# A change to a kernel

A Trainium2 kernel in Tile for eight cores. Each change is traced through the code before it is run; then its result is given, and at the end why.

## The inputs

From the reference program:

~~~python
D_MODEL = 1024
BATCH = 1
SEQ = 512
DEPTH = 2
N_MIXERS = 2
N_HEADS = 16
HEAD_DIM = D_MODEL // N_HEADS
Q_BLOCK = 128
SSM_GROUP = 16
N_GROUPS = D_MODEL // SSM_GROUP
STATE = 64
D_FF = ((8 * D_MODEL // 3 + 127) // 128) * 128
CONV_W = 3
N_ATTN = (DEPTH + 1) // 2
N_SSM = DEPTH // 2
EPS = 1e-6
DT_MIN = 1e-3
DT_MAX = 1e-1
kernel_name = "hybrid_stickbreak_s5_convffn_adaln"
_drawn_inputs = setup_float32
def setup_float32(seed: int = 0) -> dict:
    key = jax.random.key(0)
    ks = iter(jax.random.split(key, 40))
    nrm = lambda shape, std: jax.random.normal(next(ks), shape, jnp.float32) * std
    D, G, P, H, F = D_MODEL, N_GROUPS, STATE, SSM_GROUP, D_FF
    n_idx = jnp.arange(P, dtype=jnp.float32)
    inp = {}
    inp["x"] = nrm((BATCH, SEQ, D), 1.0)
    inp["c"] = nrm((BATCH, D), 1.0)
    inp["norm_mix"] = 1.0 + nrm((DEPTH, D), 0.02)
    inp["norm_ffn"] = 1.0 + nrm((DEPTH, D), 0.02)
    inp["w_mod"] = nrm((DEPTH, D, 6 * D), 0.5 * D ** -0.5)
    inp["b_mod"] = nrm((DEPTH, 6 * D), 0.02)
    inp["w_qkv"] = nrm((N_ATTN, D, 3 * D), D ** -0.5)
    inp["w_o_attn"] = nrm((N_ATTN, D, D), D ** -0.5)
    inp["w_in_ssm"] = nrm((N_SSM, D, D), D ** -0.5)
    inp["a_re"] = -0.5 + nrm((N_SSM, G, P), 0.01)
    inp["a_im"] = math.pi * n_idx + nrm((N_SSM, G, P), 0.01)
    inp["log_dt"] = jax.random.uniform(next(ks), (N_SSM, G), jnp.float32,
                                       math.log(DT_MIN), math.log(DT_MAX))
    inp["b_re"] = nrm((N_SSM, G, P, H), (2 * H) ** -0.5)
    inp["b_im"] = nrm((N_SSM, G, P, H), (2 * H) ** -0.5)
    inp["c_re"] = nrm((N_SSM, G, H, P), (2 * P) ** -0.5 * 4.0)
    inp["c_im"] = nrm((N_SSM, G, H, P), (2 * P) ** -0.5 * 4.0)
    inp["d_skip"] = nrm((N_SSM, D), 1.0)
    inp["w_glu"] = nrm((N_SSM, D, D), D ** -0.5)
    inp["b_glu"] = nrm((N_SSM, D), 0.02)
    inp["w_o_ssm"] = nrm((N_SSM, D, D), D ** -0.5)
    inp["w_up"] = nrm((DEPTH, D, 2 * F), D ** -0.5)
    inp["conv_w"] = nrm((DEPTH, CONV_W, 2 * F), CONV_W ** -0.5)
    inp["conv_b"] = nrm((DEPTH, 2 * F), 0.02)
    inp["w_down"] = nrm((DEPTH, F, D), F ** -0.5)
    inp["norm_out"] = 1.0 + nrm((D,), 0.02)
    inp["w_fin"] = nrm((D, 2 * D), 0.5 * D ** -0.5)
    inp["b_fin"] = nrm((2 * D,), 0.02)
    return inp
def setup_float32(seed=0):
    import zlib
    import numpy as np
    out = dict(_drawn_inputs(seed))
    spreads = {}
    factors = {'norm_mix': 8.0,
     'norm_ffn': 7.087,
     'a_re': 64.0,
     'b_im': 2.688,
     'c_im': 2.677,
     'b_glu': 64.0,
     'conv_b': 7.45,
     'norm_out': 8.333,
     'b_re': 2.978,
     'c_re': 2.949,
     'b_fin': 2.902}
    for name, (base, spread) in spreads.items():
        noise = np.random.default_rng([zlib.crc32(name.encode()), seed]).standard_normal(out[name].shape)
        drawn = base * np.exp(spread * noise) if base else spread * noise
        out[name] = __import__('jax').numpy.asarray(drawn.astype(out[name].dtype))
    for name, factor in factors.items():
        out[name] = (out[name] * factor).astype(out[name].dtype)
    return out
def setup_inputs():
    return {k: jnp.asarray(v).astype(jnp.bfloat16) for k, v in setup_float32(0).items()}
~~~

## The kernel

This version passes the check below. Parts that the changes do not touch are left out, as marked.

~~~python
import contextlib
import math
import concourse.bass as bass
from concourse import mybir
F32 = mybir.dt.float32
BF16 = mybir.dt.bfloat16
I32 = mybir.dt.int32
ALU = mybir.AluOpType
ACTF = mybir.ActivationFunctionType
AX = mybir.AxisListType
CORES = ("core_a", "core_b", "hbm")
GROUPS = [list(range(8))]
EPS = 1e-6
MAGIC = 12582912.0
FT = (128, 128, 96)
HT = 256
def input_shard_spec():
    return {
        "c": (None, CORES),
        "w_mod": (None, CORES, None),
        "w_fin": (CORES, None),
        "w_o_attn": (None, None, CORES),
        "w_in_ssm": (None, None, CORES),
        "w_glu": (None, None, CORES),
        "w_o_ssm": (None, None, CORES),
        "b_glu": (None, CORES),
        "d_skip": (None, CORES),
# ... lines 28 to 36 left out
def kernel(tc, ins, outs):
    nc = tc.nc
    out = outs[0]
    pid = nc.partition_id()
    V, A, G, S = nc.vector, nc.scalar, nc.gpsimd, nc.sync
    def mm(o, l, r, start=True, stop=True, **kw):
        nc.tensor.matmul(o, l, r, start=start, stop=stop, **kw)
    def mma(o, l, r, start=False):
        nc.tensor.matmul(o, l, r, start=start, stop=True, skip_group_check=True)
    with contextlib.ExitStack() as es:
        cp = es.enter_context(tc.sbuf_pool(name="const", bufs=1))
# ... lines 48 to 52 left out
        def ps(shape=(128, 512), dt=F32):
            return pp.tile(list(shape), dt, name="ps", tag="ps")
        def psb(shape=(128, 512), dt=F32):
            return pb.tile(list(shape), dt, name="psb", tag="psb")
        def zt(shape=(128, 2, 512)):
            return pz.tile(list(shape), F32, name="zt", tag="zt")
        def ct(shape, dt, name):
            return cp.tile(list(shape), dt, name=name)
        def wt(shape, dt, name, bufs=2):
            return wp.tile(list(shape), dt, name=name, tag=name, bufs=bufs)
        def e5(shape, dt, name):
            return cp.tile(list(shape), dt, name=name, tag="e5", bufs=4)
        def s4(shape, dt, name):
            return wp.tile(list(shape), dt, name=name, tag="s4", bufs=3)
        def sst(shape, dt, name):
            return wp.tile(list(shape), dt, name=name, tag="sst", bufs=4)
        def gat():
            return gpool.tile([128, 8, 260], BF16, name="gat", tag="gat")
        def exchange(dst, src, stream, **kw):
            with tc.collective(replica_groups=GROUPS, shared_outs=[dst], sems=1, stream=stream) as cc:
                inc = cc.remote_dma_broadcast_einops(dst, src, remote_sem=cc.sems[0], **kw)
                cc.wait_inc(cc.sems[0], inc, acquire=[dst])
        def allgather(dst, src, stream):
            exchange(dst, src, stream, repeat="R p f -> S p R f")
        def alltoall(dst, src, stream):
            exchange(dst, src, stream, rearrange="R p S f -> S p R f")
        c_nat = ct([128, 1], BF16, "c_nat")
        S.dma_start(out=c_nat[:], in_=ins["c"].rearrange("o p -> p o"))
        wm = [None, None]
        wm[0] = cp.tile([128, 6144], BF16, name="wm0", tag="w12", bufs=2)
        S.dma_start(out=wm[0][:, 0:2048], in_=ins["w_mod"][0][:, 0:2048])
        x_nat = [e5([128, 2, 1024], BF16, f"x_nat{h}") for h in range(2)]
        def load_x(h):
            S.dma_start(out=x_nat[h][:],
                        in_=ins["x"][0].rearrange("(t p) d -> p t d", p=128)[:, 2 * h:2 * h + 2, :])
        load_x(0)
        w_qkv = cp.tile([128, 8, 3, 128], BF16, name="w_qkv", tag="w6", bufs=2)
        wqv = ins["w_qkv"][0].rearrange("(k p) c -> p k c", p=128)
        def load_qkv(i):
            S.dma_start(out=w_qkv[:, :, i, :], in_=wqv[:, :, bass.ds(pid * 128 + 1024 * i, 128)])
# ... lines 93 to 96 left out
        A.dma_start(out=bnat[:], in_=ins["b_mod"].rearrange("l (t p) -> (l t) p", p=128))
        A.dma_start(out=vecs[0:16, :], in_=ins["norm_mix"].rearrange("l (k p) -> (l k) p", p=128))
        A.dma_start(out=vecs[16:32, :], in_=ins["norm_ffn"].rearrange("l (k p) -> (l k) p", p=128))
        idf = ct([128, 128], F32, "idf")
        G.memset(idf[:], 0.0)
        G.affine_select(out=idf[:], in_=idf[:], compare_op=ALU.not_equal, fill=1.0, base=0,
                        pattern=[[-1, 128]], channel_multiplier=1)
        idb = ct([128, 128], BF16, "idb")
# ... lines 105 to 110 left out
        G.affine_select(out=ntri[:], in_=nones[:], compare_op=ALU.is_gt, fill=0.0, base=0,
                        pattern=[[-1, 128]], channel_multiplier=1)
        msk = ct([128, 128], BF16, "msk")
        G.affine_select(out=msk[:], in_=ones[:], compare_op=ALU.is_gt, fill=0.0, base=0,
                        pattern=[[1, 128]], channel_multiplier=-1)
# ... lines 116 to 123 left out
        ldt = ct([4, 2], BF16, "ldt")
        vec1 = ct([34, 128], BF16, "vec1")
        G.dma_start(out=ldt[:], in_=ins["log_dt"][0].rearrange("(p g) -> p g", g=2))
        G.dma_start(out=vec1[10:14, :], in_=ins["a_re"][0].rearrange("(p g) s -> p (g s)", g=2))
        G.dma_start(out=vec1[14:18, :], in_=ins["a_im"][0].rearrange("(p g) s -> p (g s)", g=2))
# ... lines 129 to 136 left out
        def gemv(segs, nt, name, stream, alloc):
            p = alloc([128, nt, 2])
            T = 0
            for (w, n) in segs:
                for i in range(n):
                    mm(p[:, T, :], w[:, 128 * i:128 * i + 128], c2[:])
                    T += 1
            m = ct([128, nt], F32, name)
            V.tensor_reduce(m[:], p[:], AX.X, ALU.add)
            gates[name] = m
            r = wt([128, 8, 64], F32, "modr", bufs=1)
            allgather(r[:, :, 0:nt], m[:], stream)
            M = ct([128, nt], F32, name + "g")
            gates[name + "r"] = V.tensor_reduce(M[:], r[:, :, 0:nt].rearrange("p r t -> p t r"), AX.X, ALU.add)
            return M
        gates = {}
        def after(t, g):
            V.tensor_copy(t, g[0:1, 0:1])
        MA = gemv([(wm[0][:, 0:2048], 16)], 16, "mA", "M", ps)
        after(w_qkv[0:1, 0, 2, 0:1], gates["mA"])
        load_qkv(2)
        b_nat = [ct([128, 4, 16], BF16, f"b_nat{i}") for i in range(2)]
        c_natm = [ct([128, 2, 64], BF16, f"c_natm{i}") for i in range(2)]
        cwn = ct([8, 2, 352], BF16, "cwn")
        for gv in range(2):
# ... lines 162 to 169 left out
        G.dma_start(out=vec1[0:8, :], in_=ins["norm_out"].rearrange("(k p) -> k p", p=128))
        G.dma_start(out=vec1[8:9, :], in_=ins["b_glu"][:, :])
        G.dma_start(out=vec1[9:10, :], in_=ins["d_skip"][:, :])
        G.dma_start(out=vec1[18:34, :], in_=ins["b_fin"].rearrange("(t p) -> t p", p=128))
        after(x_nat[1][0:1, 0, 0:1], gates["mA"])
        load_x(1)
        after(wm[0][0:1, 2048:2049], MA)
        S.dma_start(out=wm[0][:, 2048:6144], in_=ins["w_mod"][0][:, 2048:6144])
        wsq = {nm: ct([128, 8, 128], BF16, nm) for nm in ("w_o_attn", "w_in_ssm", "w_glu", "w_o_ssm")}
        w_up, w_down = [None, None], [None, None]
        def load_sq(nm):
            after(wsq[nm][0:1, 0, 0:1], MA)
            S.dma_start(out=wsq[nm][:], in_=ins[nm][0].rearrange("(k p) c -> p k c", p=128))
        def load_ffn(l, g):
            w_up[l] = cp.tile([128, 8, 2, 352], BF16, name=f"w_up{l}", tag="w12", bufs=2)
            w_down[l] = cp.tile([128, 3, 1024], BF16, name=f"w_down{l}", tag="w6", bufs=2)
            for gv in range(2):
                after(w_up[l][0:1, 0, gv, 0:1], g)
                S.dma_start(out=w_up[l][:, :, gv, :],
                            in_=ins["w_up"][l].rearrange("(k p) c -> p k c", p=128)[:, :, bass.ds(pid * 352 + 2816 * gv, 352)])
            after(w_down[l][0:1, 0, 0:1], g)
            S.dma_start(out=w_down[l][:, 0:2, :], in_=ins["w_down"][l][0:256, :].rearrange("(k p) c -> p k c", p=128))
            after(w_down[l][0:1, 2, 0:1], g)
            S.dma_start(out=w_down[l][0:96, 2, :], in_=ins["w_down"][l][256:352, :])
        load_sq("w_o_attn")
        load_ffn(0, MA)
        wm[1] = cp.tile([128, 6144], BF16, name="wm1", tag="w12", bufs=2)
        wfin = ct([128, 2048], BF16, "wfin")
        def tvec(src, n, name):
            p = psb([128, n], BF16)
            nc.tensor.transpose(p[:], src[:], idb[0:n, 0:n])
            o = ct([128, n], F32, name)
            V.tensor_copy(o[:], p[:])
            return o
        vT = tvec(vecs, 32, "vT")
        bT = tvec(bnat, 96, "bT")
        def rstd(ss, n, name):
            v = wt([128, n], F32, "rv")
            V.tensor_scalar(v[:], ss, 1.0 / 1024, EPS, ALU.mult, ALU.add)
            y = wt([128, n], F32, "ry")
            sh = wt([128, n], I32, "rsh")
            V.tensor_scalar(sh[:], v[:].bitcast(I32), 1, None, ALU.logical_shift_right)
            V.tensor_tensor(y[:].bitcast(I32), rmag[:, 0:n], sh[:], ALU.subtract)
            V.tensor_scalar(v[:], v[:], -0.5, None, ALU.mult)
            t = wt([128, n], F32, "rt")
# ... lines 215 to 219 left out
        def rbc(r):
# ... lines 221 to 228 left out
            R = wt([128, HT], F32, "Rb", bufs=3)
# ... lines 230 to 234 left out
        def xprep(h):
            for k2 in range(4):
                tp = ps([128, 2, HT], BF16)
                for k in range(2):
                    for t in range(2):
                        nc.tensor.transpose(tp[:, k, 128 * t:128 * t + 128],
                                            x_nat[h][:, t, 128 * (2 * k2 + k):128 * (2 * k2 + k) + 128], idb[:])
                V.tensor_copy(xT[h][:, 2 * k2:2 * k2 + 2, :], tp[:])
            ss0 = wt([128, 2], F32, "ss0")
            for t in range(2):
                sj = wt([128, 1024], BF16, "sqj", bufs=1)
                A.activation(sj[:], x_nat[h][:, t, :], ACTF.Square, accum_out=ss0[:, t:t + 1])
            r = rstd(ss0[:], 2, "r0")
            r0[h] = ct([128, 2], F32, f"r0{h}")
            V.tensor_copy(r0[h][:], r[:])
            R0[h] = rbc(r0[h])
        def own(v, name):
            o = ct([128, 1], F32, name)
            V.tensor_copy(o[:], v[:, bass.ds(pid, 1)])
            return o
        def modvec(M, t0, b0, name):
            o = ct([128, 8], F32, name)
            b = bT[:, b0:b0 + 8] if b0 < 96 else vT1[:, b0 - 78:b0 - 70]
            V.tensor_tensor(o[:], M[:, t0:t0 + 8], b, ALU.add)
            return o
        def scalevec(M, t0, b0, g, name):
            o = modvec(M, t0, b0, name)
            V.scalar_tensor_tensor(o[:], o[:], 1.0, g, ALU.add, ALU.mult)
            return o
        def bfvec(v, name):
            o = ct([128, 8], BF16, name)
            V.tensor_copy(o[:], v[:])
            return o
        s0 = scalevec(MA, 8, 8, vT[:, 0:8], "s0")
        sh0 = bfvec(modvec(MA, 0, 0, "sh0f32"), "sh0")
        xprep(0)
        wq2 = [e5([128, 4, 2, 256], BF16, f"wq2{i}") for i in range(2)]
        wv1 = ct([128, 8, 128], BF16, "wv1")
        for k in range(8):
            src = w_qkv[:, k, 0:2, :].rearrange("p a c -> p (a c)")
            A.activation(wq2[k // 4][:, k % 4, 0, :], src, ACTF.Copy, scale=s0[:, k:k + 1])
            V.scalar_tensor_tensor(wq2[k // 4][:, k % 4, 1, :], src, s0[:, k:k + 1], wq2[k // 4][:, k % 4, 0, :], ALU.mult, ALU.subtract)
            V.tensor_scalar(wv1[:, k, :], w_qkv[:, k, 2, :], s0[:, k:k + 1], None, ALU.mult)
        qk = [[ct([128, 2, HT], BF16, f"qk{h}{i}") for i in range(2)] for h in range(2)]
        vb = [ct([128, 2, 128], BF16, f"vb{h}") for h in range(2)]
        shp = ps([128, 132])
        for i in range(2):
            for k in range(8):
                mm(shp[:, 128 + i:129 + i], w_qkv[:, k, i, :], sh0[:, k:k + 1], start=(k == 0), stop=(k == 7))
        for k in range(8):
            mm(shp[:, 0:128], sh0[:, k:k + 1].broadcast_to([128, 128]), w_qkv[:, k, 2, :], start=(k == 0), stop=(k == 7))
        shv = ct([128, 130], F32, "shv")
        V.tensor_copy(shv[:], shp[:, 0:130])
        with tc.issue_after(gates["mAr"].ins):
            xprep(1)
        def qkv(h):
            qp = zt([128, 2, 512])
            for k in range(8):
                for i in range(2):
                    for hl in range(2):
                        mm(qp[:, i, 0:HT], wq2[k // 4][:, k % 4, hl, 128 * i:128 * i + 128], xT[h][:, k, :],
                           start=(k == 0 and hl == 0), stop=(k == 7 and hl == 1))
            vp = ps([128, 2, 128])
            for t in range(2):
                for k in range(8):
                    mm(vp[:, t, :], xT[h][:, k, 128 * t:128 * t + 128], wv1[:, k, :], start=(k == 0), stop=(k == 7))
            t_ = wt([128, 2, HT], F32, "qkt", bufs=1)
            V.tensor_tensor(t_[:], qp[:, :, 0:HT], R0[h][:].unsqueeze(1).broadcast_to([128, 2, HT]), ALU.mult)
            for i in (1, 0):
                b = shv[:, 128 + i:129 + i]
                A.activation(qk[h][i][:, 0, :], t_[:, i, :], ACTF.Identity, bias=b)
                V.scalar_tensor_tensor(qk[h][i][:, 1, :], t_[:, i, :], b, qk[h][i][:, 0, :], ALU.add, ALU.subtract)
            for t in range(2):
                V.scalar_tensor_tensor(vb[h][:, t, :], vp[:, t, :], r0[h][:, t:t + 1], shv[:, 0:128], ALU.mult, ALU.add)
        with tc.issue_after(gates["mAr"].ins):
            cwT = ct([128, 3, 2, 8], F32, "cwT")
            for i, n in enumerate(FT):
                cpt = psb([128, 2, 8], BF16)
                for gv in range(2):
                    nc.tensor.transpose(cpt[0:n, gv, :], cwn[:, gv, 128 * i:128 * i + n], idb[0:8, 0:8])
                V.tensor_copy(cwT[0:n, i, :, :], cpt[0:n, :, :])
            wsum = ct([128, 3, 2, 2], F32, "wsum")
            for i, n in enumerate(FT):
                V.tensor_reduce(wsum[0:n, i, :, :], cwT[0:n, i, :, 0:6].rearrange("p g (l t) -> p g l t", t=3), AX.X, ALU.add)
        def conv_diag(l):
            diag = e5([128, 3, 2, 3, 128], BF16, f"f{l}_diag")
            for i, n in enumerate(FT):
                for gv in range(2):
                    for tp_ in range(3):
                        sc = cwT[0:n, i, gv, 3 * l + tp_:3 * l + tp_ + 1]
                        if l == 0:
                            G.tensor_scalar(diag[0:n, i, gv, tp_, 0:n], idb[0:n, 0:n], sc, None, ALU.mult)
                        else:
                            A.activation(diag[0:n, i, gv, tp_, 0:n], idb[0:n, 0:n], ACTF.Copy, scale=sc)
            return diag
        def scores(h, kh):
            diag = h == kh
            z = zt()
            wd = 384 if diag else 512
            for hd in range(2):
                hs = slice(64 * hd, 64 * hd + 64)
                for kk in range(2):
                    q0 = 128 if (diag and kk == 1) else 0
                    for n, (a, b) in enumerate(((0, 0), (1, 0), (0, 1))):
                        mma(z[:, hd, 256 * kk:256 * kk + HT - q0], qk[kh][1][hs, a, 128 * kk:128 * kk + 128],
                            qk[h][0][hs, b, q0:HT], start=(kk == 0 and n == 0))
            sp = s4([128, 2, 512], F32, "sp")
            A.activation(sp[:, :, 0:wd], z[:, :, 0:wd], ACTF.Softplus, scale=0.125)
            sb = wt([128, 2, 512], BF16, "spb", bufs=3)
            if diag:
                V.tensor_tensor(sb[:].rearrange("p h (b c) -> p h b c", b=2)[:, :, :, 0:128],
                                sp[:].rearrange("p h (b c) -> p h b c", b=2)[:, :, :, 0:128],
                                msk[:].unsqueeze(1).unsqueeze(1).broadcast_to([128, 2, 2, 128]), ALU.mult)
                V.tensor_copy(sb[:, :, 128:256], sp[:, :, 128:256])
            else:
                V.tensor_copy(sb[:, :, 0:wd], sp[:, :, 0:wd])
            return z, sp, sb, wd, diag
        def weights(grp, later):
            z, sp, sb, wd, diag = grp
            for hd in range(2):
                hi = slice(256, 384) if diag else slice(256, 512)
                c1 = slice(128, 256) if diag else slice(0, 256)
                mma(z[:, hd, hi], ntri[:], sb[:, hd, hi])
                mma(z[:, hd, 0:256], ntri[:], sb[:, hd, 0:256])
                mma(z[:, hd, c1], nones[:], sb[:, hd, hi])
                for lsb in later:
                    for kk in range(2):
                        mma(z[:, hd, 256 * kk:256 * kk + 256], nones[:], lsb[:, hd, 0:256])
                        mma(z[:, hd, 256 * kk + 128:256 * kk + 256], nones[:], lsb[:, hd, 256:384])
            V.scalar_tensor_tensor(sp[:, :, 0:wd], z[:, :, 0:wd], 0.125, sp[:, :, 0:wd], ALU.mult, ALU.subtract)
            w = wt([128, 2, 512], BF16, "wexp")
            A.activation(w[:, :, 0:wd], sp[:, :, 0:wd], ACTF.Exp)
            if diag:
                wv = w[:].rearrange("p h (b c) -> p h b c", b=2)[:, :, :, 0:128]
                V.tensor_tensor(wv, wv, msk[:].unsqueeze(1).unsqueeze(1).broadcast_to([128, 2, 2, 128]), ALU.mult)
            return w
        def pv(o, w, kh, diag, first):
            for hd in range(2):
                hs = slice(64 * hd, 64 * hd + 64)
                mma(o[hs, 0:HT], vb[kh][:, 0, hs], w[:, hd, 0:256], start=first)
                if diag:
                    mma(o[hs, 128:HT], vb[kh][:, 1, hs], w[:, hd, 256:384])
                else:
                    mma(o[hs, 0:HT], vb[kh][:, 1, hs], w[:, hd, 256:512])
        streams = ("A", "B")
        o_all = []
        def o_send(h, o):
            oT = wt([128, HT], BF16, "oT")
            A.activation(oT[:], o[:], ACTF.Copy)
            g = gat()
            allgather(g[:, :, 0:HT], oT[:], streams[h])
            o_all.append(g)
        diag0 = conv_diag(0)
        qkv(0)
        gA = scores(0, 0)
        wA = weights(gA, [])
        oA = ps([128, HT])
        pv(oA, wA, 0, True, True)
        o_send(0, oA)
        with tc.issue_after(gates["mAr"].ins):
            vT1 = tvec(vec1, 34, "vT1")
            ldx = ct([4, 128], BF16, "ldx")
            V.tensor_copy(ldx[:].rearrange("p (g s) -> p g s", g=2), ldt[:].unsqueeze(2).broadcast_to([4, 2, 64]))
            lps = psb([128, 4], BF16)
            nc.tensor.transpose(lps[:], ldx[:], idb[0:4, 0:4])
            dt = ct([128, 4], F32, "dt")
            A.activation(dt[:], lps[:], ACTF.Exp)
            are, aim = vT1[:, 10:14], vT1[:, 14:18]
            la = ct([128, 4], F32, "la")
            V.tensor_tensor(la[:], are, dt[:], ALU.mult)
            y1 = ct([128, 4], F32, "y1")
            V.scalar_tensor_tensor(y1[:], aim, 1.0 / (2 * math.pi), dt[:], ALU.mult, ALU.mult)
            def frac(dst, src, tmp):
                V.tensor_scalar(tmp, src, MAGIC, MAGIC, ALU.add, ALU.subtract)
                V.tensor_tensor(dst, src, tmp, ALU.subtract)
            tmp4 = ct([128, 4], F32, "tmp4")
            frac(y1[:], y1[:], tmp4[:])
            y8 = ct([128, 4], F32, "y8")
            V.tensor_scalar(y8[:], y1[:], 8.0, None, ALU.mult)
            frac(y8[:], y8[:], tmp4[:])
            ang = sst([128, 2, 4, 73], F32, "ang")
            V.tensor_tensor(ang[:, 0, :, 0:9], y1[:].unsqueeze(2).broadcast_to([128, 4, 9]),
                            cidx[:, 0:9].unsqueeze(1).broadcast_to([128, 4, 9]), ALU.mult)
            V.tensor_tensor(ang[:, 0, :, 9:73], y8[:].unsqueeze(2).broadcast_to([128, 4, 64]),
                            cidx[:].unsqueeze(1).broadcast_to([128, 4, 64]), ALU.mult)
            V.tensor_scalar(ang[:, 1, :, :], ang[:, 0, :, :], 0.25, None, ALU.add)
            angt = sst([128, 2, 4, 73], F32, "angt")
            frac(ang[:], ang[:], angt[:])
            trig = angt
            A.activation(trig[:], ang[:], ACTF.Sin, scale=2 * math.pi * (1 - 1e-6))
            mag = ct([128, 4, 9], F32, "mag")
            V.tensor_tensor(mag[:], la[:].unsqueeze(2).broadcast_to([128, 4, 9]),
                            cidx[:, 0:9].unsqueeze(1).broadcast_to([128, 4, 9]), ALU.mult)
            A.activation(mag[:], mag[:], ACTF.Exp)
            ar = ct([128, 4, 9], F32, "ar")
            ai = ct([128, 4, 9], F32, "ai")
            V.tensor_tensor(ar[:], mag[:], trig[:, 1, :, 0:9], ALU.mult)
            V.tensor_tensor(ai[:], mag[:], trig[:, 0, :, 0:9], ALU.mult)
            rcos = ct([128, 4, 2, 64], F32, "rcos")
            rsin = ct([128, 4, 2, 64], F32, "rsin")
            dec = ct([128, 4, 2, 32], F32, "dec")
            for ri in range(2):
                V.tensor_copy(rcos[:, :, ri, :], trig[:, 1, :, 9:73])
                V.tensor_scalar(rsin[:, :, ri, :], trig[:, 0, :, 9:73], (1.0 if ri == 0 else -1.0), None, ALU.mult)
                V.tensor_copy(dec[:, :, ri, :], mag[:, :, 8:9].broadcast_to([128, 4, 32]))
            V.memset(dec[:, :, :, 0:1], 0.0)
            fr = ct([128, 4], F32, "fr")
            fi = ct([128, 4], F32, "fi")
            den = ct([128, 4], F32, "den")
            am1 = ct([128, 4], F32, "am1")
            V.tensor_scalar(am1[:], ar[:, :, 1], -1.0, None, ALU.add)
            V.tensor_tensor(den[:], are, are, ALU.mult)
            V.tensor_tensor(tmp4[:], aim, aim, ALU.mult)
            V.tensor_tensor(den[:], den[:], tmp4[:], ALU.add)
            V.reciprocal(den[:], den[:])
            V.tensor_tensor(fr[:], am1[:], are, ALU.mult)
            V.tensor_tensor(tmp4[:], ai[:, :, 1], aim, ALU.mult)
            V.tensor_tensor(fr[:], fr[:], tmp4[:], ALU.add)
            V.tensor_tensor(fr[:], fr[:], den[:], ALU.mult)
            V.tensor_tensor(fi[:], ai[:, :, 1], are, ALU.mult)
            V.tensor_tensor(tmp4[:], am1[:], aim, ALU.mult)
            V.tensor_tensor(fi[:], fi[:], tmp4[:], ALU.subtract)
            V.tensor_tensor(fi[:], fi[:], den[:], ALU.mult)
            bb = [ct([128, 4, 16], F32, f"bb{i}") for i in range(2)]
            bt = ct([128, 4, 16], F32, "bt")
            frb = fr[:].unsqueeze(2).broadcast_to([128, 4, 16])
            fib = fi[:].unsqueeze(2).broadcast_to([128, 4, 16])
            V.tensor_tensor(bb[0][:], b_nat[0][:], frb, ALU.mult)
            V.tensor_tensor(bt[:], b_nat[1][:], fib, ALU.mult)
            V.tensor_tensor(bb[0][:], bb[0][:], bt[:], ALU.subtract)
            V.tensor_tensor(bb[1][:], b_nat[1][:], frb, ALU.mult)
            V.tensor_tensor(bt[:], b_nat[0][:], fib, ALU.mult)
            V.tensor_tensor(bb[1][:], bb[1][:], bt[:], ALU.add)
            cc_ = [ct([128, 4, 16], F32, f"cc{i}") for i in range(2)]
            cpadb = ct([128, 2, 4, 32], BF16, "cpadb")
            for i in range(2):
                cps2 = psb([128, 4, 2, 16], BF16)
                nc.tensor.transpose(cps2[:].rearrange("p a b c -> p (a b c)"), c_natm[i][:].rearrange("p a b -> p (a b)"), idb[:])
                V.scalar_tensor_tensor(cpadb[:, i, :, :].rearrange("p a (b c) -> p a b c", b=2), cps2[:],
                                       (1.0 if i == 0 else -1.0), mk2[:], ALU.mult, ALU.mult)
                for g in range(2):
                    V.tensor_copy(cc_[i][64 * g:64 * g + 64, :, :], cps2[64 * g:64 * g + 64, :, g, :])
        qkv(1)
        MB = gemv([(wm[0][:, 2048:6144], 32)], 32, "mB", "M", psb)
        after(wm[1][0:1, 0:1], gates["mB"])
        S.dma_start(out=wm[1][:], in_=ins["w_mod"][1])
        after(wfin[0:1, 0:1], gates["mB"])
        S.dma_start(out=wfin[:], in_=ins["w_fin"][:, :])
        for nm in ("w_in_ssm", "w_glu", "w_o_ssm"):
            load_sq(nm)
        gB1 = scores(1, 1)
        gB0 = scores(1, 0)
        wB1 = weights(gB1, [])
        oB = ps([128, HT])
        pv(oB, wB1, 1, True, True)
        wB0 = weights(gB0, [gB1[2]])
        pv(oB, wB0, 0, False, False)
        o_send(1, oB)
        g10 = own(modvec(MB, 0, 16, "g10a"), "g10")
        s0f = own(scalevec(MB, 16, 32, vT[:, 16:24], "s0fa"), "s0f")
        sh0f = bfvec(modvec(MB, 8, 24, "sh0fa"), "sh0f")
        g20 = own(modvec(MB, 24, 40, "g20a"), "g20")
        def proj_own(w, src):
            p = ps([128, HT])
            for k in range(8):
                mm(p[:], w[:, k, :], src[:, k, 0:HT], start=(k == 0), stop=(k == 7))
            return p
        def sumsq(x, pay):
            sq = wt([128, HT], BF16, "sq")
            A.activation(sq[:], x[:], ACTF.Square)
            sp_ = ps([128, 2])
            for t in range(2):
                mm(sp_[:, t:t + 1], sq[:, 128 * t:128 * t + 128], ones[:, 0:1])
            V.tensor_copy(pay[:, HT:HT + 4].bitcast(F32), sp_[:])
        def gather_norm(pay, h):
            allp = gat()
            allgather(allp[:].bitcast(I32), pay[:].bitcast(I32), streams[h])
            ssr = wt([128, 2], F32, "ssr")
            V.tensor_reduce(ssr[:], allp[:, :, HT:HT + 4].bitcast(F32).rearrange("p r t -> p t r"), AX.X, ALU.add)
            return allp, rstd(ssr[:], 2, "r")
        def norm_send(x, s, h):
            pay = wt([128, HT + 4], BF16, "pay")
            V.tensor_scalar(pay[:, 0:HT], x[:], s[:, 0:1], None, ALU.mult)
            sumsq(x, pay)
            return gather_norm(pay, h)
        def ffn_prep(l, shv_, name, diag):
            bias = ct([128, 3, 2], F32, name + "_bias")
            pad = ct([128, 3, 2], F32, name + "_pad")
            for i, n in enumerate(FT):
                pq = psb([128, 2])
                for gv in range(2):
                    for k in range(8):
                        mm(pq[0:n, gv:gv + 1], w_up[l][:, k, gv, 128 * i:128 * i + n], shv_[:, k:k + 1],
                           start=(k == 0), stop=(k == 7))
                V.tensor_scalar(pad[0:n, i, :], pq[0:n, :], -1.0, None, ALU.mult)
                for gv in range(2):
                    V.scalar_tensor_tensor(bias[0:n, i, gv:gv + 1], pq[0:n, gv:gv + 1], wsum[0:n, i, gv, l:l + 1],
                                           cwT[0:n, i, gv, 6 + l:7 + l], ALU.mult, ALU.add)
            return diag, bias, pad
        halo = {}
        def ffn(l, ns, prep, h):
# ... lines 536 to 538 left out
            R = None
            us = []
            def up(i):
# ... lines 542 to 547 left out
                if R is None:
                    R = rbc(r)
# ... lines 550 to 557 left out
            def conv(i):
                n = FT[i]
                p = ps([128, 2, HT])
                for gv in range(2):
                    for tp_ in range(3):
                        mm(p[0:n, gv, :], diag[0:n, i, gv, tp_, 0:n], us[i][0:n, gv, tp_:tp_ + HT], start=(tp_ == 0), stop=(tp_ == 2))
                sg = wt([128, HT], F32, "sg")
                A.activation(sg[0:n, :], p[0:n, 0, :], ACTF.Silu, bias=bias[0:n, i, 0:1])
                V.scalar_tensor_tensor(act[0:n, i, :], p[0:n, 1, :], bias[0:n, i, 1:2], sg[0:n, :], ALU.add, ALU.mult)
# ... lines 567 to 585 left out
            alltoall(drecv[:, :, 0:HT], dsend[:], streams[h])
            return drecv
        def ffn_end(drecv, x, g2):
            p = ps([128, HT])
            for k in range(8):
                mm(p[:], idb[:], drecv[:, k, 0:HT], start=(k == 0), stop=(k == 7))
            xn = wt([128, HT], F32, "xres", bufs=6)
            V.scalar_tensor_tensor(xn[:], p[:], g2[:, 0:1], x[:], ALU.mult, ALU.add)
            return xn
        x1, ns = [], []
        for h in range(2):
# ... lines 597 to 599 left out
            x = wt([128, HT], F32, "xres", bufs=6)
            V.scalar_tensor_tensor(x[:], yp[:], g10[:, 0:1], xown[:], ALU.mult, ALU.add)
            x1.append(x)
            ns.append(norm_send(x, s0f, h))
        aB = e5([128, 2, 8, 4, 2, 16], BF16, "aB")
        CA = e5([128, 2, 8, 4, 2, 16], BF16, "CA")
        sh4 = [128, 8, 4, 16]
        for (dst, m, n0, neg) in ((aB, bb, 0, False), (CA, cc_, 1, True)):
            arb = ar[:, :, n0:n0 + 8].rearrange("p a n -> p n a").unsqueeze(3).broadcast_to(sh4)
            aib = ai[:, :, n0:n0 + 8].rearrange("p a n -> p n a").unsqueeze(3).broadcast_to(sh4)
            m0b = m[0][:].unsqueeze(1).broadcast_to(sh4)
            m1b = m[1][:].unsqueeze(1).broadcast_to(sh4)
            for ri in range(2):
                ta, tb = sst(sh4, F32, "ta"), sst(sh4, F32, "tb")
                V.tensor_tensor(ta[:], arb, (m0b, m1b)[ri], ALU.mult)
                V.tensor_tensor(tb[:], aib, (m1b, m0b)[ri], ALU.mult)
                if ri == 0:
                    V.tensor_tensor(ta[:], ta[:], tb[:], ALU.subtract)
                elif neg:
                    V.scalar_tensor_tensor(ta[:], ta[:], -1.0, tb[:], ALU.mult, ALU.subtract)
                else:
                    V.tensor_tensor(ta[:], ta[:], tb[:], ALU.add)
                for g in range(2):
                    A.activation(dst[:, ri, :, :, g, :].rearrange("p n a h -> p (n a) h"),
                                 ta[:].rearrange("p n a h -> p (n a) h"), ACTF.Copy, scale=mk2[:, 0, g, 0:1])
        aBv = aB[:].rearrange("p r n a g h -> p r n (a g h)")
        CAv = CA[:].rearrange("p r n a g h -> p r n (a g h)")
        vB = e5([128, 8, 2, 128], BF16, "vB")
        for j2 in range(4):
            tp = psb([128, 4, 128], BF16)
            for a in range(2):
                for ri in range(2):
                    nc.tensor.transpose(tp[:, a * 2 + ri, :], aBv[:, ri, 7 - (2 * j2 + a), :], idb[:])
            A.activation(vB[:, 2 * j2:2 * j2 + 2, :, :].rearrange("p a b c -> p (a b c)"),
                         tp[:].rearrange("p a c -> p (a c)"), ACTF.Copy)
        Kbd = ct([128, 8, 128], BF16, "Kbd")
        G.memset(Kbd[:], 0.0)
        kps = psb([128, 8, 32])
        for tau in range(8):
            for p in range(4):
                for ri in range(2):
                    mm(kps[32 * p:32 * p + 32, tau, :], aBv[:, ri, tau, 32 * p:32 * p + 32], cpadb[:, ri, p, :],
                       start=(ri == 0), stop=(ri == 1), skip_group_check=True)
        for p in range(4):
            V.tensor_copy(Kbd[32 * p:32 * p + 32, :, 32 * p:32 * p + 32], kps[32 * p:32 * p + 32, :, :])
        V.scalar_tensor_tensor(Kbd[:, 0, :], idf[:], vT1[:, 9:10], Kbd[:, 0, :], ALU.mult, ALU.add)
        prep0 = ffn_prep(0, sh0f, "f0", diag0)
        dr = [ffn(0, ns[h], prep0, h) for h in range(2)]
        M1 = gemv([(wm[1], 48), (wfin, 16)], 64, "m1", "M", psb)
        s1 = own(scalevec(M1, 8, 56, vT[:, 8:16], "s1a"), "s1")
        sh1 = bfvec(modvec(M1, 0, 48, "sh1a"), "sh1")
        g11 = own(modvec(M1, 16, 64, "g11a"), "g11")
        V.tensor_scalar(g11[:], g11[:], 0.5, None, ALU.mult)
        s1f = own(scalevec(M1, 32, 80, vT[:, 24:32], "s1fa"), "s1f")
        sh1f = bfvec(modvec(M1, 24, 72, "sh1fa"), "sh1f")
        g21 = own(modvec(M1, 40, 88, "g21a"), "g21")
        sf = own(scalevec(M1, 56, 104, vT1[:, 0:8], "sfa"), "sf")
        shf = modvec(M1, 48, 96, "shf")
        bgl = ct([128, 1], F32, "bgl")
        V.tensor_scalar(bgl[:], vT1[:, 8:9], 0.5, None, ALU.mult)
        load_ffn(1, g20)
        x2, ns = [], []
        for h in range(2):
            x2.append(ffn_end(dr[h], x1[h], g20))
            ns.append(norm_send(x2[h], s1, h))
        sup = psb([128, 1])
        for k in range(8):
            mm(sup[:], wsq["w_in_ssm"][:, k, :], sh1[:, k:k + 1], start=(k == 0), stop=(k == 7))
# ... lines 668 to 670 left out
        def ssm(h):
            hall, r = ns[h]
            up_ = proj_own(wsq["w_in_ssm"], hall)
            R = rbc(r)
# ... lines 675 to 702 left out
            Z = wt([128, 4, 2, 32], F32, "Z")
# ... lines 704 to 707 left out
                V.tensor_copy(Sb[:, :, :, 0:1], prev["S"][:, :, :, 32:33])
# ... lines 709 to 724 left out
        def glu(h, zb, z_all):
            gp = proj_own(wsq["w_glu"], z_all)
            th = wt([128, HT], F32, "th")
            A.activation(th[:], gp[:], ACTF.Tanh, bias=bgl[:, 0:1], scale=0.5)
            gb = wt([128, HT], BF16, "gb")
            V.scalar_tensor_tensor(gb[:], th[:], 1.0, zb[:], ALU.add, ALU.mult)
            g_all = gat()
            allgather(g_all[:, :, 0:HT], gb[:], streams[h])
            return g_all
        def ssm_out(h, g_all):
            yp2 = proj_own(wsq["w_o_ssm"], g_all)
            x3 = wt([128, HT], F32, "xres", bufs=6)
            V.scalar_tensor_tensor(x3[:].rearrange("p (c j) -> p c j", j=8), yp2[:].rearrange("p (j c) -> p c j", j=8), g11[:, 0:1],
                                   x2[h][:].rearrange("p (c j) -> p c j", j=8), ALU.mult, ALU.add)
            return x3
# ... lines 740 to 775 left out
~~~

## The check

Each version is built for the chip and then run in the instruction-level simulator with its race detector on. The run must end, and the outputs must be finite and agree with the reference within bounds. A version can fail by a data race, a semaphore race, a deadlock, NaN or inf, wrong values, a read of memory that it has not written, or a refusal by the build. The simulator fills memory that was never written with NaN and refuses most reads of bytes that still belong to an earlier tile. Tile gives a tile its slot at its first write; tiles of one tag take their slots in the order in which the code first writes them, while other ready work may be reordered; a deadlock over slots is found when the kernel is built.

## Change 1, to the kernel above

~~~diff
--- before.py
+++ after.py
@@ -40,7 +40,7 @@
     pid = nc.partition_id()
     V, A, G, S = nc.vector, nc.scalar, nc.gpsimd, nc.sync
     def mm(o, l, r, start=True, stop=True, **kw):
-        nc.tensor.matmul(o, l, r, start=start, stop=stop, **kw)
+        return nc.tensor.matmul(o, l, r, start=start, stop=stop, **kw)
     def mma(o, l, r, start=False):
         nc.tensor.matmul(o, l, r, start=start, stop=True, skip_group_check=True)
     with contextlib.ExitStack() as es:
@@ -193,6 +193,8 @@
             S.dma_start(out=w_down[l][0:96, 2, :], in_=ins["w_down"][l][256:352, :])
         load_sq("w_o_attn")
         load_ffn(0, MA)
+        for nm in ("w_in_ssm", "w_glu", "w_o_ssm"):
+            load_sq(nm)
         wm[1] = cp.tile([128, 6144], BF16, name="wm1", tag="w12", bufs=2)
         wfin = ct([128, 2048], BF16, "wfin")
         def tvec(src, n, name):
@@ -274,7 +276,7 @@
             src = w_qkv[:, k, 0:2, :].rearrange("p a c -> p (a c)")
             A.activation(wq2[k // 4][:, k % 4, 0, :], src, ACTF.Copy, scale=s0[:, k:k + 1])
             V.scalar_tensor_tensor(wq2[k // 4][:, k % 4, 1, :], src, s0[:, k:k + 1], wq2[k // 4][:, k % 4, 0, :], ALU.mult, ALU.subtract)
-            V.tensor_scalar(wv1[:, k, :], w_qkv[:, k, 2, :], s0[:, k:k + 1], None, ALU.mult)
+            gates["w"] = V.tensor_scalar(wv1[:, k, :], w_qkv[:, k, 2, :], s0[:, k:k + 1], None, ALU.mult)
         qk = [[ct([128, 2, HT], BF16, f"qk{h}{i}") for i in range(2)] for h in range(2)]
         vb = [ct([128, 2, 128], BF16, f"vb{h}") for h in range(2)]
         shp = ps([128, 132])
@@ -285,7 +287,7 @@
             mm(shp[:, 0:128], sh0[:, k:k + 1].broadcast_to([128, 128]), w_qkv[:, k, 2, :], start=(k == 0), stop=(k == 7))
         shv = ct([128, 130], F32, "shv")
         V.tensor_copy(shv[:], shp[:, 0:130])
-        with tc.issue_after(gates["mAr"].ins):
+        with tc.issue_after(gates["w"].ins):
             xprep(1)
         def qkv(h):
             qp = zt([128, 2, 512])
@@ -306,7 +308,7 @@
                 V.scalar_tensor_tensor(qk[h][i][:, 1, :], t_[:, i, :], b, qk[h][i][:, 0, :], ALU.add, ALU.subtract)
             for t in range(2):
                 V.scalar_tensor_tensor(vb[h][:, t, :], vp[:, t, :], r0[h][:, t:t + 1], shv[:, 0:128], ALU.mult, ALU.add)
-        with tc.issue_after(gates["mAr"].ins):
+        with tc.issue_after(gates["w"].ins):
             cwT = ct([128, 3, 2, 8], F32, "cwT")
             for i, n in enumerate(FT):
                 cpt = psb([128, 2, 8], BF16)
@@ -322,10 +324,7 @@
                 for gv in range(2):
                     for tp_ in range(3):
                         sc = cwT[0:n, i, gv, 3 * l + tp_:3 * l + tp_ + 1]
-                        if l == 0:
-                            G.tensor_scalar(diag[0:n, i, gv, tp_, 0:n], idb[0:n, 0:n], sc, None, ALU.mult)
-                        else:
-                            A.activation(diag[0:n, i, gv, tp_, 0:n], idb[0:n, 0:n], ACTF.Copy, scale=sc)
+                        A.activation(diag[0:n, i, gv, tp_, 0:n], idb[0:n, 0:n], ACTF.Copy, scale=sc)
             return diag
         def scores(h, kh):
             diag = h == kh
@@ -384,87 +383,92 @@
             g = gat()
             allgather(g[:, :, 0:HT], oT[:], streams[h])
             o_all.append(g)
-        diag0 = conv_diag(0)
         qkv(0)
+        MB = gemv([(wm[0][:, 2048:6144], 32)], 32, "mB", "M", psb)
+        after(wm[1][0:1, 0:1], gates["mB"])
+        for i in range(3):
+            S.dma_start(out=wm[1][:, 2048 * i:2048 * i + 2048], in_=ins["w_mod"][1][:, 2048 * i:2048 * i + 2048])
+        after(wfin[0:1, 0:1], gates["mB"])
+        S.dma_start(out=wfin[:], in_=ins["w_fin"][:, :])
         gA = scores(0, 0)
         wA = weights(gA, [])
         oA = ps([128, HT])
         pv(oA, wA, 0, True, True)
         o_send(0, oA)
-        with tc.issue_after(gates["mAr"].ins):
+        with tc.issue_after(gates["w"].ins):
             vT1 = tvec(vec1, 34, "vT1")
             ldx = ct([4, 128], BF16, "ldx")
-            V.tensor_copy(ldx[:].rearrange("p (g s) -> p g s", g=2), ldt[:].unsqueeze(2).broadcast_to([4, 2, 64]))
+            G.tensor_copy(ldx[:].rearrange("p (g s) -> p g s", g=2), ldt[:].unsqueeze(2).broadcast_to([4, 2, 64]))
             lps = psb([128, 4], BF16)
             nc.tensor.transpose(lps[:], ldx[:], idb[0:4, 0:4])
             dt = ct([128, 4], F32, "dt")
             A.activation(dt[:], lps[:], ACTF.Exp)
             are, aim = vT1[:, 10:14], vT1[:, 14:18]
             la = ct([128, 4], F32, "la")
-            V.tensor_tensor(la[:], are, dt[:], ALU.mult)
+            G.tensor_tensor(la[:], are, dt[:], ALU.mult)
             y1 = ct([128, 4], F32, "y1")
-            V.scalar_tensor_tensor(y1[:], aim, 1.0 / (2 * math.pi), dt[:], ALU.mult, ALU.mult)
+            G.scalar_tensor_tensor(y1[:], aim, 1.0 / (2 * math.pi), dt[:], ALU.mult, ALU.mult)
             def frac(dst, src, tmp):
-                V.tensor_scalar(tmp, src, MAGIC, MAGIC, ALU.add, ALU.subtract)
-                V.tensor_tensor(dst, src, tmp, ALU.subtract)
+                G.tensor_scalar(tmp, src, MAGIC, MAGIC, ALU.add, ALU.subtract)
+                G.tensor_tensor(dst, src, tmp, ALU.subtract)
             tmp4 = ct([128, 4], F32, "tmp4")
             frac(y1[:], y1[:], tmp4[:])
             y8 = ct([128, 4], F32, "y8")
-            V.tensor_scalar(y8[:], y1[:], 8.0, None, ALU.mult)
+            G.tensor_scalar(y8[:], y1[:], 8.0, None, ALU.mult)
             frac(y8[:], y8[:], tmp4[:])
             ang = sst([128, 2, 4, 73], F32, "ang")
-            V.tensor_tensor(ang[:, 0, :, 0:9], y1[:].unsqueeze(2).broadcast_to([128, 4, 9]),
+            G.tensor_tensor(ang[:, 0, :, 0:9], y1[:].unsqueeze(2).broadcast_to([128, 4, 9]),
                             cidx[:, 0:9].unsqueeze(1).broadcast_to([128, 4, 9]), ALU.mult)
-            V.tensor_tensor(ang[:, 0, :, 9:73], y8[:].unsqueeze(2).broadcast_to([128, 4, 64]),
+            G.tensor_tensor(ang[:, 0, :, 9:73], y8[:].unsqueeze(2).broadcast_to([128, 4, 64]),
                             cidx[:].unsqueeze(1).broadcast_to([128, 4, 64]), ALU.mult)
-            V.tensor_scalar(ang[:, 1, :, :], ang[:, 0, :, :], 0.25, None, ALU.add)
+            G.tensor_scalar(ang[:, 1, :, :], ang[:, 0, :, :], 0.25, None, ALU.add)
             angt = sst([128, 2, 4, 73], F32, "angt")
             frac(ang[:], ang[:], angt[:])
             trig = angt
             A.activation(trig[:], ang[:], ACTF.Sin, scale=2 * math.pi * (1 - 1e-6))
             mag = ct([128, 4, 9], F32, "mag")
-            V.tensor_tensor(mag[:], la[:].unsqueeze(2).broadcast_to([128, 4, 9]),
+            G.tensor_tensor(mag[:], la[:].unsqueeze(2).broadcast_to([128, 4, 9]),
                             cidx[:, 0:9].unsqueeze(1).broadcast_to([128, 4, 9]), ALU.mult)
             A.activation(mag[:], mag[:], ACTF.Exp)
             ar = ct([128, 4, 9], F32, "ar")
             ai = ct([128, 4, 9], F32, "ai")
-            V.tensor_tensor(ar[:], mag[:], trig[:, 1, :, 0:9], ALU.mult)
-            V.tensor_tensor(ai[:], mag[:], trig[:, 0, :, 0:9], ALU.mult)
+            G.tensor_tensor(ar[:], mag[:], trig[:, 1, :, 0:9], ALU.mult)
+            G.tensor_tensor(ai[:], mag[:], trig[:, 0, :, 0:9], ALU.mult)
             rcos = ct([128, 4, 2, 64], F32, "rcos")
             rsin = ct([128, 4, 2, 64], F32, "rsin")
             dec = ct([128, 4, 2, 32], F32, "dec")
             for ri in range(2):
-                V.tensor_copy(rcos[:, :, ri, :], trig[:, 1, :, 9:73])
-                V.tensor_scalar(rsin[:, :, ri, :], trig[:, 0, :, 9:73], (1.0 if ri == 0 else -1.0), None, ALU.mult)
-                V.tensor_copy(dec[:, :, ri, :], mag[:, :, 8:9].broadcast_to([128, 4, 32]))
-            V.memset(dec[:, :, :, 0:1], 0.0)
+                G.tensor_copy(rcos[:, :, ri, :], trig[:, 1, :, 9:73])
+                G.tensor_scalar(rsin[:, :, ri, :], trig[:, 0, :, 9:73], (1.0 if ri == 0 else -1.0), None, ALU.mult)
+                G.tensor_copy(dec[:, :, ri, :], mag[:, :, 8:9].broadcast_to([128, 4, 32]))
+            G.memset(dec[:, :, :, 0:1], 0.0)
             fr = ct([128, 4], F32, "fr")
             fi = ct([128, 4], F32, "fi")
             den = ct([128, 4], F32, "den")
             am1 = ct([128, 4], F32, "am1")
-            V.tensor_scalar(am1[:], ar[:, :, 1], -1.0, None, ALU.add)
-            V.tensor_tensor(den[:], are, are, ALU.mult)
-            V.tensor_tensor(tmp4[:], aim, aim, ALU.mult)
-            V.tensor_tensor(den[:], den[:], tmp4[:], ALU.add)
+            G.tensor_scalar(am1[:], ar[:, :, 1], -1.0, None, ALU.add)
+            G.tensor_tensor(den[:], are, are, ALU.mult)
+            G.tensor_tensor(tmp4[:], aim, aim, ALU.mult)
+            G.tensor_tensor(den[:], den[:], tmp4[:], ALU.add)
             V.reciprocal(den[:], den[:])
-            V.tensor_tensor(fr[:], am1[:], are, ALU.mult)
-            V.tensor_tensor(tmp4[:], ai[:, :, 1], aim, ALU.mult)
-            V.tensor_tensor(fr[:], fr[:], tmp4[:], ALU.add)
-            V.tensor_tensor(fr[:], fr[:], den[:], ALU.mult)
-            V.tensor_tensor(fi[:], ai[:, :, 1], are, ALU.mult)
-            V.tensor_tensor(tmp4[:], am1[:], aim, ALU.mult)
-            V.tensor_tensor(fi[:], fi[:], tmp4[:], ALU.subtract)
-            V.tensor_tensor(fi[:], fi[:], den[:], ALU.mult)
+            G.tensor_tensor(fr[:], am1[:], are, ALU.mult)
+            G.tensor_tensor(tmp4[:], ai[:, :, 1], aim, ALU.mult)
+            G.tensor_tensor(fr[:], fr[:], tmp4[:], ALU.add)
+            G.tensor_tensor(fr[:], fr[:], den[:], ALU.mult)
+            G.tensor_tensor(fi[:], ai[:, :, 1], are, ALU.mult)
+            G.tensor_tensor(tmp4[:], am1[:], aim, ALU.mult)
+            G.tensor_tensor(fi[:], fi[:], tmp4[:], ALU.subtract)
+            G.tensor_tensor(fi[:], fi[:], den[:], ALU.mult)
             bb = [ct([128, 4, 16], F32, f"bb{i}") for i in range(2)]
             bt = ct([128, 4, 16], F32, "bt")
             frb = fr[:].unsqueeze(2).broadcast_to([128, 4, 16])
             fib = fi[:].unsqueeze(2).broadcast_to([128, 4, 16])
-            V.tensor_tensor(bb[0][:], b_nat[0][:], frb, ALU.mult)
-            V.tensor_tensor(bt[:], b_nat[1][:], fib, ALU.mult)
-            V.tensor_tensor(bb[0][:], bb[0][:], bt[:], ALU.subtract)
-            V.tensor_tensor(bb[1][:], b_nat[1][:], frb, ALU.mult)
-            V.tensor_tensor(bt[:], b_nat[0][:], fib, ALU.mult)
-            V.tensor_tensor(bb[1][:], bb[1][:], bt[:], ALU.add)
+            G.tensor_tensor(bb[0][:], b_nat[0][:], frb, ALU.mult)
+            G.tensor_tensor(bt[:], b_nat[1][:], fib, ALU.mult)
+            G.tensor_tensor(bb[0][:], bb[0][:], bt[:], ALU.subtract)
+            G.tensor_tensor(bb[1][:], b_nat[1][:], frb, ALU.mult)
+            G.tensor_tensor(bt[:], b_nat[0][:], fib, ALU.mult)
+            G.tensor_tensor(bb[1][:], bb[1][:], bt[:], ALU.add)
             cc_ = [ct([128, 4, 16], F32, f"cc{i}") for i in range(2)]
             cpadb = ct([128, 2, 4, 32], BF16, "cpadb")
             for i in range(2):
@@ -475,13 +479,6 @@
                 for g in range(2):
                     V.tensor_copy(cc_[i][64 * g:64 * g + 64, :, :], cps2[64 * g:64 * g + 64, :, g, :])
         qkv(1)
-        MB = gemv([(wm[0][:, 2048:6144], 32)], 32, "mB", "M", psb)
-        after(wm[1][0:1, 0:1], gates["mB"])
-        S.dma_start(out=wm[1][:], in_=ins["w_mod"][1])
-        after(wfin[0:1, 0:1], gates["mB"])
-        S.dma_start(out=wfin[:], in_=ins["w_fin"][:, :])
-        for nm in ("w_in_ssm", "w_glu", "w_o_ssm"):
-            load_sq(nm)
         gB1 = scores(1, 1)
         gB0 = scores(1, 0)
         wB1 = weights(gB1, [])
@@ -497,7 +494,7 @@
         def proj_own(w, src):
             p = ps([128, HT])
             for k in range(8):
-                mm(p[:], w[:, k, :], src[:, k, 0:HT], start=(k == 0), stop=(k == 7))
+                gates["proj"] = mm(p[:], w[:, k, :], src[:, k, 0:HT], start=(k == 0), stop=(k == 7))
             return p
         def sumsq(x, pay):
             sq = wt([128, HT], BF16, "sq")
@@ -601,6 +598,7 @@
             V.scalar_tensor_tensor(x[:], yp[:], g10[:, 0:1], xown[:], ALU.mult, ALU.add)
             x1.append(x)
             ns.append(norm_send(x, s0f, h))
+        projB = gates["proj"]
         aB = e5([128, 2, 8, 4, 2, 16], BF16, "aB")
         CA = e5([128, 2, 8, 4, 2, 16], BF16, "CA")
         sh4 = [128, 8, 4, 16]
@@ -609,43 +607,47 @@
             aib = ai[:, :, n0:n0 + 8].rearrange("p a n -> p n a").unsqueeze(3).broadcast_to(sh4)
             m0b = m[0][:].unsqueeze(1).broadcast_to(sh4)
             m1b = m[1][:].unsqueeze(1).broadcast_to(sh4)
+            E = V if neg else G
             for ri in range(2):
                 ta, tb = sst(sh4, F32, "ta"), sst(sh4, F32, "tb")
-                V.tensor_tensor(ta[:], arb, (m0b, m1b)[ri], ALU.mult)
-                V.tensor_tensor(tb[:], aib, (m1b, m0b)[ri], ALU.mult)
+                E.tensor_tensor(ta[:], arb, (m0b, m1b)[ri], ALU.mult)
+                E.tensor_tensor(tb[:], aib, (m1b, m0b)[ri], ALU.mult)
                 if ri == 0:
-                    V.tensor_tensor(ta[:], ta[:], tb[:], ALU.subtract)
+                    E.tensor_tensor(ta[:], ta[:], tb[:], ALU.subtract)
                 elif neg:
                     V.scalar_tensor_tensor(ta[:], ta[:], -1.0, tb[:], ALU.mult, ALU.subtract)
                 else:
-                    V.tensor_tensor(ta[:], ta[:], tb[:], ALU.add)
+                    E.tensor_tensor(ta[:], ta[:], tb[:], ALU.add)
                 for g in range(2):
                     A.activation(dst[:, ri, :, :, g, :].rearrange("p n a h -> p (n a) h"),
                                  ta[:].rearrange("p n a h -> p (n a) h"), ACTF.Copy, scale=mk2[:, 0, g, 0:1])
-        aBv = aB[:].rearrange("p r n a g h -> p r n (a g h)")
-        CAv = CA[:].rearrange("p r n a g h -> p r n (a g h)")
-        vB = e5([128, 8, 2, 128], BF16, "vB")
-        for j2 in range(4):
-            tp = psb([128, 4, 128], BF16)
-            for a in range(2):
-                for ri in range(2):
-                    nc.tensor.transpose(tp[:, a * 2 + ri, :], aBv[:, ri, 7 - (2 * j2 + a), :], idb[:])
-            A.activation(vB[:, 2 * j2:2 * j2 + 2, :, :].rearrange("p a b c -> p (a b c)"),
-                         tp[:].rearrange("p a c -> p (a c)"), ACTF.Copy)
-        Kbd = ct([128, 8, 128], BF16, "Kbd")
-        G.memset(Kbd[:], 0.0)
-        kps = psb([128, 8, 32])
-        for tau in range(8):
+        with tc.issue_after(gates["proj"].ins):
+            aBv = aB[:].rearrange("p r n a g h -> p r n (a g h)")
+            CAv = CA[:].rearrange("p r n a g h -> p r n (a g h)")
+            vB = e5([128, 8, 2, 128], BF16, "vB")
+            for j2 in range(4):
+                tp = psb([128, 4, 128], BF16)
+                for a in range(2):
+                    for ri in range(2):
+                        nc.tensor.transpose(tp[:, a * 2 + ri, :], aBv[:, ri, 7 - (2 * j2 + a), :], idb[:])
+                A.activation(vB[:, 2 * j2:2 * j2 + 2, :, :].rearrange("p a b c -> p (a b c)"),
+                             tp[:].rearrange("p a c -> p (a c)"), ACTF.Copy)
+            Kbd = ct([128, 8, 128], BF16, "Kbd")
+            G.memset(Kbd[:], 0.0)
+            kps = psb([128, 8, 32])
+            for tau in range(8):
+                for p in range(4):
+                    for ri in range(2):
+                        mm(kps[32 * p:32 * p + 32, tau, :], aBv[:, ri, tau, 32 * p:32 * p + 32], cpadb[:, ri, p, :],
+                           start=(ri == 0), stop=(ri == 1), skip_group_check=True)
             for p in range(4):
-                for ri in range(2):
-                    mm(kps[32 * p:32 * p + 32, tau, :], aBv[:, ri, tau, 32 * p:32 * p + 32], cpadb[:, ri, p, :],
-                       start=(ri == 0), stop=(ri == 1), skip_group_check=True)
-        for p in range(4):
-            V.tensor_copy(Kbd[32 * p:32 * p + 32, :, 32 * p:32 * p + 32], kps[32 * p:32 * p + 32, :, :])
-        V.scalar_tensor_tensor(Kbd[:, 0, :], idf[:], vT1[:, 9:10], Kbd[:, 0, :], ALU.mult, ALU.add)
+                V.tensor_copy(Kbd[32 * p:32 * p + 32, :, 32 * p:32 * p + 32], kps[32 * p:32 * p + 32, :, :])
+            V.scalar_tensor_tensor(Kbd[:, 0, :], idf[:], vT1[:, 9:10], Kbd[:, 0, :], ALU.mult, ALU.add)
+        diag0 = conv_diag(0)
         prep0 = ffn_prep(0, sh0f, "f0", diag0)
         dr = [ffn(0, ns[h], prep0, h) for h in range(2)]
-        M1 = gemv([(wm[1], 48), (wfin, 16)], 64, "m1", "M", psb)
+        with tc.issue_after(projB.ins):
+            M1 = gemv([(wm[1], 48), (wfin, 16)], 64, "m1", "M", psb)
         s1 = own(scalevec(M1, 8, 56, vT[:, 8:16], "s1a"), "s1")
         sh1 = bfvec(modvec(M1, 0, 48, "sh1a"), "sh1")
         g11 = own(modvec(M1, 16, 64, "g11a"), "g11")
~~~

### Trace

1. The hunks in order:
   - `mm` now returns the matmul.
   - `load_sq` for `w_in_ssm`, `w_glu`, `w_o_ssm` moves up behind `load_ffn(0, MA)`.
   - `gates["w"]` records the `wv1` write. Three `issue_after` blocks use it in place of `gates["mAr"]`.
   - `conv_diag` always uses `A.activation`.
   - `diag0` moves from before `qkv(0)` to after `Kbd`, which alters the order of tag `e5`.
   - The `MB` gemv moves up to just after `qkv(0)` (tags `psb`, `modr`, stream "M"). The `wm[1]` load becomes three DMAs.
   - The SSM constants move from V to G, except `V.reciprocal` and the copies that read `cps2`.
   - `gates["proj"]` and `projB` are new. The `aB` products run on G and the `CA` products on V.
   - The `vB`/`Kbd` block sits under `issue_after(gates["proj"].ins)`, and `M1` under `issue_after(projB.ins)`.

2. Names before use. `gates = {}` stands before the first gemv. `gates["w"]` is set eight times, k=0..7, before `xprep(1)`, so its last value is the k=7 instruction. `gates["proj"]` is set in `proj_own`. Line 597 is left out, but the printed loop reads `yp[:]` from a [128, HT] result, and lines 597 to 599 presumably call `proj_own` with `w_o_attn`. If they did not, `gates["proj"]` would be missing. The loop contains no other printed source of `yp`, and the name of the added key points at that call. `.ins` is taken from V results already; a matmul result is expected to carry it too.

3. Weight loads. Does anything read the three `wsq` tiles twice-loaded or unloaded? Each has its own `ct` slot. `after(wsq[nm][0:1, 0, 0:1], MA)` writes one element, then the DMA overwrites the whole tile, a tracked write after write. The old loop is deleted, so each is loaded once. Readers are `ssm`, `glu`, `ssm_out` and `sup`, all later.

4. Tag `w12`, two slots: wm0 slot 0, w_up0 slot 1, wm1 slot 0, w_up1 whichever is freed first. wm1's first write in code is `after(wm[1][0:1, 0:1], gates["mB"])`. It follows the gemv whose 32 products read `wm[0][:, 2048:6144]`. The three DMAs cover 0:2048, 2048:4096 and 4096:6144, and i=2 ends at 6144, the tile width. Only chunk 0 overlaps the marker element. Could chunks 1 or 2 land on live wm0 bytes? The slot belongs to wm1 only after wm0's release, which depends on every accessor of wm0, the MB matmuls included. The missing marker costs at most timing. `M1` reads all 48 column blocks, each covered by one chunk.

5. Tag `e5`, four slots. Old order: x_nat0, x_nat1, wq20, wq21, diag0, aB, CA, vB. New order: the same first four, then aB→x_nat0, CA→x_nat1, vB→wq20, diag0→wq21. x_nat0 is last read in the printed code by `xprep(0)`, x_nat1 by `xprep(1)`, and wq2 by `qkv(1)`. All these reads are traced before the new tiles' writes. diag0's slot waits on `qkv(1)`, and its first write must follow vB's. vB waits for transposes held behind `projB`. Does `projB` need diag0? Its inputs are `w_o_attn` and the gathered attention result; diag0 is first read in `ffn`. There is no ring. A later `conv_diag(1)` (in left-out lines) would take aB's slot, whose last printed readers are the vB transposes and the `kps` matmuls. Whether `ssm` draws from `e5` is left out.

6. Up to M1's `p`, tag `psb` order is now vT, bT, three `cpt`, MB's `p`, vT1, `lps`, two `cps2`, four `tp`, `kps`, three `pq`, M1's `p`. MB's `p` is [128,32,2] fp32 = 256 bytes, freed by `V.tensor_reduce(m[:], ...)`. That reduce is under no hold. The `cpt` copies are held behind `gates["w"]`, which needs `s0` (from MA) and the `w_qkv` DMA. Neither needs MB, so MB's matmuls get their slot.

7. The `gates["w"]` holds. A held V instruction waits for the k=7 `wv1` write. Does that write depend on a held one? Its inputs are `w_qkv` and `s0`. `s0` needs `vT`, `bT` and `MA`, all unheld. `xprep(1)` takes `ps` slots after `shp`. The `shp` matmuls need `sh0` and `w_qkv`, and `V.tensor_copy(shv...)` frees them unheld. Closed by the operand list of the `wv1` line.

8. `projB` holds. These act on TensorE only, as the anchor is a matmul. After h=1's projection come sumsq's matmuls, the vB transposes, `kps`, `pq`, the matmuls of `ffn(0, ...)` and `M1`. `projB` waits on gather B of `oT`, sent by peers whose sends precede their own `projB`. M1's `modr` buffer (bufs=1) is free after MB's reduce. The ready signals of a collective are exempt from the hold. No peer can be waiting for a send that lies behind the instruction which waits for that peer.

9. Stream "M" order is MA, MB, M1, as before. Only its place against A moves. `modr` is read by MA's reduce before MB's data may arrive. All cores run the same program, so MB's send needs `c2`, `wm[0]` and peers' readiness, with nothing from stream A.

10. G operands. GpSimd has no PSUM access, as the Trainium skill's PSUM page states.
    - `la`, `y1`: `are`, `aim` are slices of `vT1`, which is `ct` (SBUF). `dt` is the SBUF output of ACT, while `lps` itself is read by `A.activation`.
    - `ang`, `mag`, `trig`, `rcos`, `rsin`, `dec`, `fr`, `fi`, `bb`, `bt`, `b_nat`, `cidx`: all SBUF.
    - `cps2` is PSUM and its readers remain V.
    - `kps` is read by `V.tensor_copy`.
    
    Shapes are unchanged and hold at most three free dims, such as [128, 8, 4, 16]. `G.scalar_tensor_tensor` for `y1` is the only new instruction type on G. The Trainium skill does not say whether Pool takes it; this is a residual risk of refusal.

11. G after G. The Trainium skill's GPSIMD page warns that consecutive Pool instructions do not order different cores' partitions. `V.reciprocal(den)` also sits between G instructions. Every G reader here uses the partitions its producer wrote, 128 on 128, or 4 on 4 for `ldx`, so each Q7 core reads its own share. Tile also adds the waits for tracked dependencies. `tmp4` is used by G alone, in program order. In-place forms such as `frac(y1[:], y1[:], tmp4[:])` match element for element.

12. Values. `frac` rounds by adding 12582912 and subtracting it; this needs fp32 rounding between the two ops. The GPSIMD page says the ordinary elementwise path computes in fp32. If the two-op form kept more precision, `tmp` would equal `src` and the fraction would be zero. fp32 registers do not do that. `V.memset`→`G.memset` on `dec` column 0 follows the `dec` copies over the same bytes, and that order is tracked.

13. `conv_diag` on ACT: `scale=sc` is an fp32 [n,1] SBUF operand and `idb` is bf16 in SBUF. It writes idb times sc over 0:n. n = 128, 128, 96 match the reads `diag[0:n, i, gv, tp_, 0:n]`. Unwritten columns 96:128 of i=2 are unread in `conv`.

14. Tag `sst`, four slots: ang, angt, then ta/tb four times. ta, tb of aB ri=0 take slots 2 and 3. ri=1 takes ang's and angt's, whose last readers (the Sin activation for ang, `trig` into `rcos`, `rsin`, `ar`, `ai` for angt) come earlier. CA's pairs then wait on the ACT reads of `ta` and on G's reads of `tb`; those depend on nothing of CA.

15. The `kps` block is only indented. In each quadrant p, the ri=0 start clears the bank's bits and ri=1 adds at once to the same columns. Finished tau columns keep their data, since only bits are cleared. TensorE order is kept. `G.memset(Kbd)` still precedes the four V copies.

16. Weighing. No ring, unwritten read or illegal memory operand appears in the printed lines. The riskiest new access is the wm1 load into wm0's slot, whose chunks 1 and 2 carry no marker. It is closed by the gemv reads of `wm[0][:, 2048:6144]`, all of which must finish before wm0's release. Second is `G.scalar_tensor_tensor`, with a small chance of refusal, and third the left-out users of `e5`. The forecast is a pass.

Verdict before the run: it passes the check (chance of passing: 81 in 100).

### Result

The version was refused by the build.

~~~text
ValueError: I-614: Engine Pool is invalid for TensorScalarPtr instruction. Must be DVE. A scalar_tensor_tensor runs only on the Vector engine (DVE), and the compiler refuses the program. Use nc.vector.scalar_tensor_tensor
~~~

## Trying a fix

Step 10 named this fault. The message's TensorScalarPtr on engine Pool, a `scalar_tensor_tensor`, is the `y1` line, the only such call on `G`. It must be issued on `V`. Splitting it into two Pool instructions would also build, but one word keeps the instruction and its rounding.

~~~diff
--- before.py
+++ after.py
@@ -408,5 +408,5 @@
             G.tensor_tensor(la[:], are, dt[:], ALU.mult)
             y1 = ct([128, 4], F32, "y1")
-            G.scalar_tensor_tensor(y1[:], aim, 1.0 / (2 * math.pi), dt[:], ALU.mult, ALU.mult)
+            V.scalar_tensor_tensor(y1[:], aim, 1.0 / (2 * math.pi), dt[:], ALU.mult, ALU.mult)
             def frac(dst, src, tmp):
                 G.tensor_scalar(tmp, src, MAGIC, MAGIC, ALU.add, ALU.subtract)
~~~

No printed `scalar_tensor_tensor` is left on `G`; the one beside `E` is written on `V`. The line reads `vT1` and `dt` in SBUF, and Tile orders it before the first `frac` on `G`. Its hold behind `gates["w"]` leads to nothing that needs `y1`, and it adds no tile. The refusal may hide a ring over tag `e5` or another refusal in what was moved; the printed lines show neither, so a pass is likelier. Chance of passing: 84 in 100.

The patched version passed the check.

The run confirms that `y1` on `V` removes the refusal, and that no ring over tag `e5` or second refusal lay behind it; the patched version was not run on a chip. The patch cures the fault. Beyond the operands' own order it puts the line back in the Vector engine's queue and, through `issue_after`, behind `gates["w"]`, a hold that the Pool instructions of the block do not get. It gives up one instruction of the move to Pool. That splitting the line into two Pool instructions "would also build" is likely, but no run tested it.

## Why change 1 failed

The deciding rule comes from the build's message: Pool is no legal engine for a `scalar_tensor_tensor`, wherever its operands lie. Here `aim`, `dt` and `y1` are all in SBUF, so the engine alone is refused. Before the change the call was written `V.scalar_tensor_tensor(y1[:], ...)`, and no printed line issued one on `G`.

On a chip. The build refuses this version, so no program exists and nothing reaches a chip.

The trace in hindsight. Step 10 went wrong. It reached the line and singled out its instruction type, but left the opcode's legality on Pool as a residual risk, which step 16 ranked "a small chance of refusal". Memory and shape were checked; the opcode was not.

The printed code gave a weak hint, weak because `E` is `V` there anyway: in the `aB`/`CA` loop the edit spells `E.tensor_tensor` for the other forms but keeps `V.scalar_tensor_tensor` in the `neg` branch. Step 10 also called this "the only new instruction type on G", yet `G.tensor_tensor` and `G.tensor_copy` are absent from the original's printed `G` lines too. Step 1's list of what stays on V was incomplete: besides `V.reciprocal` and the copies that read `cps2`, the `V.scalar_tensor_tensor` that writes `cpadb` stays there.

Step 14's slot count holds: ang, angt, then two pairs for `aB` and two for `CA`. Step 12's "fp32 registers do not do that" was an assertion; the patched version keeps `frac` on `G` and its outputs agree with the reference.

To carry over. When a change moves instructions from the Vector engine to Pool by renaming the engine, check each opcode for Pool separately from its operands: `scalar_tensor_tensor` is refused there, while `tensor_tensor`, `tensor_scalar` and `tensor_copy` as used here build.
